# A change to a kernel

A Trainium2 kernel in raw Bass. Each change is traced through the code before it is run; then its result is given, and at the end why.

## The inputs

From the reference program:

~~~python
D_MODEL = 1024
BATCH = 1
SEQ = 256
DEPTH = 1
CHUNK = 64
EPS = 1e-6
GLA_HEADS = 4
GLA_DK = 128
GLA_DV = 128
GLA_LOWRANK = 16
GLA_TAU = 16.0
GLA_QK = GLA_HEADS * GLA_DK
GLA_V = GLA_HEADS * GLA_DV
SGU_GROUPS = 4
SGU_GROUP_DIM = 128
SGU_BLOCK = 128
SGU_W = SGU_GROUPS * SGU_GROUP_DIM
PEER_HEADS = 8
PEER_DKEY = 256
PEER_NKEYS = 128
PEER_TOPK = 16
PEER_EXPERTS = PEER_NKEYS * PEER_NKEYS
PEER_TOKEN_BLOCK = 128
IN_COLS = (GLA_QK, GLA_QK, GLA_V, GLA_V, GLA_LOWRANK, SGU_W, SGU_W, D_MODEL, D_MODEL)
IN_WIDTH = sum(IN_COLS)
ATTN_HEADS = 8
ATTN_QK_DIM = 32
ATTN_V_DIM = 2 * ATTN_QK_DIM
ATTN_WIDTH = ATTN_HEADS * ATTN_V_DIM
Q_BLOCK = 128
SSM_HEADS = 16
SSM_HEAD_DIM = 64
SSM_WIDTH = SSM_HEADS * SSM_HEAD_DIM
SSM_GROUPS = 2
SSM_HEADS_PER_GROUP = SSM_HEADS // SSM_GROUPS
SSM_STATE = 128
CONV_WIDTH = 4
CHUNK_2 = 128
MIX_WIDTH = ATTN_WIDTH + SSM_WIDTH
D_FF = 2816
Q_COLS = ATTN_HEADS * 2 * ATTN_QK_DIM
K_COLS = ATTN_HEADS * 2 * ATTN_QK_DIM
def setup_inputs(seed=0):
    out = dict(first_inputs(seed))
    for name, value in second_inputs(seed + 1).items():
        if name != "x":
            out[name + "_2"] = value
    return out
def setup_inputs(seed=0):
    import zlib
    import numpy as np
    out = dict(_drawn_inputs(seed))
    spreads = {}
    factors = {'gla_norm_g': 7.925,
     'sgu_ln_g': 11.824,
     'sgu_ln_b': 11.82,
     'sgu_b': 8.311,
     'lambda_q1_2': 8.0,
     'lambda_k1_2': 6.248,
     'lambda_k2_2': 45.925,
     'attn_subln_g_2': 3.068,
     'conv_b_2': 3.429,
     'ffn2_post_g_2': 3.571,
     'norm2_g': 2.829}
    for name, (base, spread) in spreads.items():
        noise = np.random.default_rng([zlib.crc32(name.encode()), seed]).standard_normal(out[name].shape)
        drawn = base * np.exp(spread * noise) if base else spread * noise
        out[name] = __import__('jax').numpy.asarray(drawn.astype(out[name].dtype))
    for name, factor in factors.items():
        out[name] = (out[name] * factor).astype(out[name].dtype)
    return out
~~~

## The kernel

This version passes the check below. Parts that the changes do not touch are left out, as marked.

~~~python
import math
from contextlib import ExitStack
import concourse.bass as bass
from concourse import mybir
P = 128
T, D = 256, 1024
NT, NK = T // P, D // P
RING = 3
PART = 1024
ITEM = 2 * PART
NBUF = 3
EPS = 1e-6
GLA_H, GLA_TAU, CH = 4, 16.0, 64
LOWR = 16
# ... lines 15 to 20 stand in the diff
AT_H, AT_D, AT_V = 8, 32, 64
LAMBDA_INIT = 0.8 - 0.6 * math.exp(0.0)
# ... lines 23 to 29 left out
EXP0 = 2 * len(PANELS1)
FFA0 = EXP0 + P
FFI = 3 * NF // 2
MIX0 = FFA0 + FFI
RAW2 = MIX0 + 2 * 8
# ... lines 35 to 41 stand in the diff
S_FFA = S_EXP + 2 * P
S_MIX = S_FFA + 3 * NF
S_XB, S_ZZ = S_MIX + 12, S_MIX + 24
S_WM = S_MIX + 32
S_FFB = S_WM + 8
S_END = S_FFB + 3 * NF
# ... lines 48 to 56 left out
_parts, _counted = 0, 0
# ... lines 58 to 90 left out
def _wide(name, count, order=range(4)):
# ... lines 92 to 106 left out
assert _parts == S_EXP
for _n in range(EARLY):
# ... lines 109 to 115 stand in the diff
_part(other=("a_used", P - 1)), _part(main="ex3")
_use(*[(f"ex{i}", "dve") for i in range(4)])
# ... lines 118 to 138 left out
assert _parts == S_WM
_wide("wm", 8)
assert _parts == S_FFB
FFB_COUNT = _counted
# ... lines 143 to 149 stand in the diff
           ("xs", 4), ("bm", 1), ("pt", 6), ("att", 2), ("ssm", 4), ("ffb", 4)]
T_AT, _n = {}, 0
# ... lines 152 to 154 left out
STREAMS = {"n1": (0, "norm1"), "ya": (0, "gla"), "yb": (4, None), "mg": (0, None), "n2": (0, "norm2"),
# ... lines 156 to 164 left out
def program(nc, x, panels1, experts, ffa, panels2, ffb, cols, conv_cols, w_low, w_gate_up, w_sgu, k12, w_dt,
            row_ln, row_post, row_small, row_lam, out):
    f32 = mybir.dt.float32
    u32 = mybir.dt.uint32
# ... lines 169 to 174 left out
    with ctx:
        def sb(name, shape, dt=f32):
            return ctx.enter_context(nc.sbuf_tensor(name, shape, dt))
        def sem(name):
            return ctx.enter_context(nc.semaphore(name))
        raw = sb("raw", [P, RING, ITEM])
        whi = sb("whi", [P, NBUF, PART], f32r)
        wlo = sb("wlo", [P, NBUF, PART], f32r)
# ... lines 183 to 188 left out
        i1T, i2T, gT = sel[:, 0], sel[:, 1], sel[:, 2]
        ident = sb("ident", [P, P])
        iota = HAl[:, 0, 0:P]
# ... lines 192 to 195 left out
        ps = ctx.enter_context(nc.psum_tensor("ps", [P, 8, 512], f32))
# ... lines 197 to 201 left out
        class Cut:
            def __init__(self, at=0):
                self.at = at
            def __call__(self, *dims):
                n = math.prod(dims)
                v = arena[:, self.at:self.at + n]
                self.at += n
                assert self.at <= P * T - 64, self.at
                if len(dims) == 2:
                    v = v.rearrange("p (a b) -> p a b", a=dims[0])
# ... lines 212 to 218 stand in the diff
        Kk, V, R, SU, SV = (cut(NT, 512) for _ in range(5))
        GA, GB = cut(NT, D), cut(NT, D)
        L, ZA, O, OSQ = (cut(NT, 512) for _ in range(4))
        ST = cut(4, GLA_H, P)
        QT = cut(4, T)
        LNG, LNB = cut(512), cut(512)
# ... lines 225 to 230 stand in the diff
        WL = cut(NK, LOWR)
        DEC = cut(16)
        BNS, MV = cut(NT, 6), cut(NT, 2)
        assert cut.at <= TAIL_AT
        cut = Cut(TAIL_AT)
        XB1 = cut(NK * T // 2).bitcast(bf16).rearrange("p (k t) -> p k t", k=NK)
        WB1 = cut(NBUF * PART // 2).bitcast(bf16).rearrange("p (b n) -> p b n", b=NBUF)
        IOTA = cut(P)
# ... lines 239 to 256 stand in the diff
        XRAW = cut(XC, T + CONVW - 1)
        XBC = cut(XC, T)
        Z = cut(NT, D)
        AQ, AK = cut(4, T), cut(4, T)
        AV = cut(NT, 512)
        XS_AT = cut.at
        XS, XD = cut(NT, D), cut(NT, D)
# ... lines 264 to 281 left out
        cut = Cut(XS_AT)
        XB2 = cut(NK * T // 2).bitcast(bf16).rearrange("p (k t) -> p k t", k=NK)
        WB2 = cut(NBUF * PART // 2).bitcast(bf16).rearrange("p (b n) -> p b n", b=NBUF)
# ... lines 285 to 287 left out
        TA = [TA0, Cut(at_aout)(SSM_H, P)]
# ... lines 289 to 291 left out
        ASQ = prf[:, 3072:4096].rearrange("p (t n) -> p t n", t=NT)
        SSQ = prf[:, 4096:6144].rearrange("p (t n) -> p t n", t=NT)
# ... lines 294 to 305 stand in the diff
        x_in = [sem(f"x_in{tt}") for tt in range(NT)]
        cols_in, low_in, consts_in, rows_in = sem("cols_in"), sem("low_in"), sem("consts_in"), sem("rows_in")
        final_in, post_in, mix_in, out_done = sem("final_in"), sem("post_in"), sem("mix_in"), sem("out_done")
        pool_const, pool_const2 = sem("pool_const"), sem("pool_const2")
        dve_step, act_step, dve_hidden = sem("dve_step"), sem("act_step"), sem("dve_hidden")
        main_done = sem("main_done")
        main_read = {"act": sem("main_read_act"), "dve": sem("main_read_dve")}
        t_done = sem("t_done")
        t_read = [sem("t_read_0"), sem("t_read_1")]
        norm_sq, norm_ms, norm_sd, norm_out = sem("norm_sq"), sem("norm_ms"), sem("norm_sd"), sem("norm_out")
        x_new, x_half = sem("x_new"), sem("x_half")
        gla_abs, gla_ln, gla_l, gla_e = sem("gla_abs"), sem("gla_ln"), sem("gla_l"), sem("gla_e")
        gla_kd, gla_state = sem("gla_kd"), sem("gla_state")
        head_ms, head_sd = sem("head_ms"), sem("head_sd")
        ya_ready, vn_ready, yb_ready, merged, masked = (sem("ya_ready"), sem("vn_ready"), sem("yb_ready"),
# ... lines 321 to 326 stand in the diff
        small_split = sem("small_split")
        gu_done, silu_done, fa_ready, fa_used = sem("gu_done"), sem("silu_done"), sem("fa_ready"), sem("fa_used")
        dt_abs, dt_ln, ad_ready = sem("dt_abs"), sem("dt_ln"), sem("ad_ready")
        conv_out, conv_silu = sem("conv_out"), sem("conv_silu")
        lam_sum, lam_exp = sem("lam_sum"), sem("lam_exp")
        att_max, att_exp, att_a, att_y = sem("att_max"), sem("att_exp"), sem("att_a"), sem("att_y")
        ta_ready, xd_ready, xskip_ready, xds_ready = (sem("ta_ready"), sem("xd_ready"), sem("xskip_ready"),
                                                      sem("xds_ready"))
        w_ready, ssm_gated, ssm_sq, ssm_y = sem("w_ready"), sem("ssm_gated"), sem("ssm_sq"), sem("ssm_y")
# ... lines 336 to 342 left out
        def read_out(eng, name):
            i = MAIN_AT[name]
            who = MAIN[i][1]
            eng.wait_ge(main_read[who], reads_upto(i, who))
# ... lines 347 to 355 left out
        def t_read_wait(eng, i):
            for stage, pairs in TSTAGES:
                j = i - T_AT[stage]
                if 0 <= j < pairs:
                    if stage in STREAMS:
                        eng.wait_ge(xt_lo, STREAM_AT[stage] + j + 1)
                    else:
                        before = sum(1 for s2, n2 in TSTAGES if s2 not in STREAMS for k in range(n2)
                                     if T_AT[s2] + k <= i and (T_AT[s2] + k) % 2 == i % 2)
                        eng.wait_ge(t_read[i % 2], before)
        def t_read_all(eng, stage, pairs):
            last = T_AT[stage] + pairs - 1
            for i in ((last, last - 1) if pairs > 1 else (last,)):
                t_read_wait(eng, i)
        def t_mine(who, stage, pairs):
            return [j for j in range(pairs) if (T_AT[stage] + j) % 2 == who]
# ... lines 372 to 378 stand in the diff
                eng.wait_ge(main_done, MAIN_AT[n] + 1)
            else:
# ... lines 381 to 403 stand in the diff
        def _(sp):
            for tt in range(NT):
                sp.dma_start(X[:, tt, :], x[0, P * tt:P * tt + P, :]).then_inc(x_in[tt], 16)
            sp.dma_start(C[:, :], cols).then_inc(cols_in, 16)
            sp.dma_start(WL, w_low).then_inc(low_in, 16)
            def wait_item_used(item):
                if item in (RAW2, RAW2 + 1):
                    sp.wait_ge(raw_used, item - RAW2 + 1)
                else:
# ... lines 413 to 438 stand in the diff
                load(MIX0 + j, panels2[j])
            stream(FFB0, FFI, ffb, S_FFB)
            for tt, (done, n) in enumerate(((x_half, 4), (x_new, 6))):
                sp.wait_ge(done, n)
                sp.dma_start(out[0, P * tt:P * tt + P, :], X[:, tt, :]).then_inc(out_done, 16)
            sp.wait_ge(out_done, 16 * NT)
        @block.gpsimd
        def _(pool):
            pool.iota(IOTA, pattern=[[1, P]], base=0, channel_multiplier=0,
                      allow_small_or_imprecise_dtypes=True).then_inc(pool_const, 1)
            pool.memset(ident[:, :], 0.0).then_inc(pool_const, 1)
            pool.memset(MDEC, 1.0).then_inc(pool_const, 1)
            pool.memset(C2, 1.0).then_inc(pool_const, 1)
            pool.memset(ALR[0:32, :], 1.0).then_inc(pool_const, 1)
            pool.wait_ge(pool_const, 5)
            pool.affine_select(out=ident[:, :], in_=ident[:, :], compare_op=ALU.not_equal, fill=1.0, base=0,
                               pattern=[[-1, P]], channel_multiplier=1).then_inc(pool_const, 1)
            pool.affine_select(out=MDEC, in_=MDEC, compare_op=ALU.is_gt, fill=0.0, base=0,
                               pattern=[[-1, P]], channel_multiplier=1).then_inc(pool_const, 1)
            pool.wait_ge(pool_const, 7)
            pool.affine_select(out=MDEC[:, 0:CH], in_=MDEC[:, 0:CH], compare_op=ALU.is_ge, fill=0.0, base=CH - 1,
                               pattern=[[0, CH]], channel_multiplier=-1).then_inc(pool_const, 1)
            pool.affine_select(out=C2[:, 0:1], in_=C2[:, 0:1], compare_op=ALU.is_ge, fill=0.0, base=CH - 1,
                               pattern=[[0, 1]], channel_multiplier=-1).then_inc(pool_const, 1)
            pool.affine_select(out=C2[:, 1:2], in_=C2[:, 1:2], compare_op=ALU.is_ge, fill=0.0, base=-CH,
                               pattern=[[0, 1]], channel_multiplier=1).then_inc(pool_const, 1)
            pool.wait_ge(rows_in, 16 * 3)
# ... lines 466 to 473 stand in the diff
            pool.memset(MGT, 1.0).then_inc(pool_const2, 1)
            pool.memset(XRAW[:, :, 0:CONVW - 1], 0.0).then_inc(pool_const2, 1)
            pool.iota(DB[:, 0:P], pattern=[[1, P]], base=0, channel_multiplier=-1,
                      allow_small_or_imprecise_dtypes=True).then_inc(pool_const2, 1)
            pool.iota(DB[:, P:384], pattern=[[1, T]], base=-P, channel_multiplier=-1,
# ... lines 479 to 488 left out
            pool.wait_ge(part_lo, S_ZZ)
# ... lines 490 to 515 left out
        def _(pe):
# ... lines 517 to 536 left out
            def chunk_in(k):
# ... lines 538 to 542 left out
                        pe.wait_ge(xt_b, B_STREAMS[stage] + (k - STREAMS[stage][0]) // 2 + 1)
# ... lines 544 to 550 stand in the diff
                    last = products(out, (wh[:, k], wl[:, k]), (XTh[:, k], XTl[:, k], x3[:, k]), False,
# ... lines 552 to 559 stand in the diff
                        pe.matmul(out[:, T:], wl[:, k], XTh[:, k], start=False, stop=False)
                    last = pe.matmul(out, wh[:, k], XT[:, k], start=k == 0, stop=k == NK - 1)
                    if k < NK - 1:
                        pe.matmul(out[:, T:], wl[:, k], XTh[:, k], start=False, stop=False)
                return last
            def v_part(outs, p, acts, start, stop, order=range(4)):
                last = []
                for i in order:
# ... lines 568 to 574 stand in the diff
            def wide_panel(names, p, chunks, start=True, order=range(4)):
                for n, k in enumerate(chunks):
                    stop = n == len(chunks) - 1
                    pe.wait_ge(part_lo, p + n + 1)
# ... lines 579 to 586 left out
            def by_token(names, p):
                for name in names:
                    claim(pe, name)
                for j in range(4):
                    pe.wait_ge(part_lo, p + j + 1)
                    for tt in range(NT):
                        t = slice(P * tt, P * tt + P)
                        for q in range(2):
                            k, c = 2 * j + q, slice(512 * q, 512 * q + 512)
# ... lines 596 to 602 stand in the diff
                    if j < 3:
                        last.then_inc(part_used, 1)
            def by_feature(names, p):
                for c in range(2 * len(names)):
                    if c % 2 == 0:
                        claim(pe, names[c // 2])
                    pe.wait_ge(part_lo, p + c + 1)
                    u_part(bank(names[c // 2])[:, T * (c % 2):T * (c % 2) + T], p + c)\
                        .then_inc(main_done if c % 2 else part_used, 1)
            def raw_panel(names, items, acts):
# ... lines 613 to 620 stand in the diff
                                last = pe.matmul(bank(names[2 * tt + hf]), acts[2 * j + k][:, P * tt:P * tt + P],
# ... lines 622 to 625 left out
            pe.wait_ge(pool_const, 6)
            transposes("n1", tiles(XN, NK), norm=0)
# ... lines 628 to 689 left out
            transposes("ya", tiles(O, 4))
# ... lines 691 to 698 left out
            transposes("yb", tiles(SU, 4))
# ... lines 700 to 702 left out
            transposes("mg", tiles(XN, NK), by_half=merged)
# ... lines 704 to 706 left out
            transposes("n2", tiles(XN, NK), norm=1)
# ... lines 708 to 721 left out
            def hidden(p, b):
                u_part(ps[:, 4 + b, 0:T], p).then_inc(h_done, 1)
            def hidden_wide(p, b):
                u_wide(ps[:, 4 + b], p).then_inc(h_done, 1)
            for n in range(UN):
                pe.wait_ge(part_lo, S_EXP + n + 1)
# ... lines 728 to 760 stand in the diff
                pe.wait_ge(h_sum, n + (1 - EARLY))
                hidden_wide(u, b)
                output(n, u + 1, n * 2 + (S_EXP + 4), b)
            def output(n, p, lo, b, start=False, stop=False):
                pe.wait_ge(part_lo, lo)
# ... lines 766 to 921 left out
        def _(act):
            steps = [0]
            parts = [0]
            def split_to(p):
                for q in range(parts[0], p + 1):
                    round_part(act, q)
                parts[0] = max(parts[0], p + 1)
# ... lines 929 to 1021 left out
            for h in range(PEER_H + 1):
# ... lines 1023 to 1026 left out
                if h:
                    b = take(f"sc{h - 1}")
                    read_done(act.activation(SC[:, 2 * h - 2:2 * h].rearrange("p a t k -> p (a t k)"), b, ACT.Copy))
            def early_gelu(n, b):
                act.wait_ge(h_done, n + 1)
                act.activation(G[:, n, :], ps[:, 4 + b, 0:T], ACT.Gelu_apprx_tanh).then_inc(gelu_done, 1)
# ... lines 1033 to 1050 stand in the diff
            act.activation(gT, t_bank("idx", 1)[:, 0:T], ACT.Copy).then_inc(t_read[1], 1)
            t_read_wait(act, T_AT["idx"] + 1)
# ... lines 1053 to 1075 stand in the diff
            split_to(S_PRE + UN - 1)
# ... lines 1077 to 1085 stand in the diff
                expert_gelu(n, n % 2)
# ... lines 1087 to 1097 stand in the diff
            expert_gelu(P - 2, 0)
            split_to(S_EXP + 2 * P - 1)
            expert_gelu(P - 1, 1)
            split_to(S_FFA + 1)
# ... lines 1102 to 1104 left out
            act.dma_start(PG, row_post[1:2, :].broadcast_to([P, D])).then_inc(post_in, 16)
# ... lines 1106 to 1112 left out
            def feed_forward(s0, base):
# ... lines 1114 to 1122 left out
                with act.Fori(1, NF // 2 - 1, 1) as i:
                    for s in range(2):
# ... lines 1125 to 1138 stand in the diff
                split_to(s0 + 3 * NF - 2)
                silu(NF - 2, 0)
# ... lines 1141 to 1150 left out
            act.dma_start(PG, row_post[2:3, :].broadcast_to([P, D])).then_inc(post_in, 16)
# ... lines 1152 to 1224 left out
            act.dma_start(PG, row_post[3:4, :].broadcast_to([P, D])).then_inc(post_in, 16)
# ... lines 1226 to 1230 left out
        def _(dve):
            steps = [0]
# ... lines 1233 to 1239 stand in the diff
                for end in (S_PRE, S_WM, S_END):
                    if p < end:
# ... lines 1242 to 1258 left out
            def norm_mean(i, parts):
                dve.wait_ge(norm_sq, sum(NORM_PARTS[:i + 1]))
                src = nst[:, i % 2, 0:2]
                if parts == 4:
                    s = nst[:, i % 2, 0:4].rearrange("p (t h) -> p t h", t=2)
                    src = nst[:, i % 2, 4:6]
# ... lines 1265 to 1300 left out
            def turned(stage, pairs, dst, gain=None):
                for j in t_mine(0, stage, pairs):
                    turned_pair(stage, j)
                    for q in range(2):
                        k = 2 * j + q
                        src = t_bank(stage, j)[:, T * q:T * q + T]
# ... lines 1307 to 1481 left out
            for side, (rank, dst) in enumerate(((IA, I1S), (IB, I2S))):
                rank = rank.rearrange("p t (h k) -> p (t h) k", h=PEER_H)
                idf = IDF.rearrange("p t (h s) k -> p (t h) s k", s=2)[:, :, side, :]
                for j in range(TOPK):
                    ins = dve.scalar_tensor_tensor(PICK[:, j, :].rearrange("p (n k) -> p n k", k=TOPK), rank, float(j),
                                                   idf[:, :, j:j + 1].broadcast_to(ranks3), ALU.is_equal, ALU.mult)
                link(ins)
# ... lines 1489 to 1505 stand in the diff
            t_read_wait(dve, T_AT["idx"] + 1)
            def gate_times(g, b):
                dve.wait_ge(gate_out, g + 1)
# ... lines 1509 to 1539 stand in the diff
                dve.tensor_copy(HAh[:, b, :], G[:, n, :]).then_inc(dve_hidden, 1)
                dve.wait_ge(dve_hidden, n + 1)
                dve.tensor_tensor(HAl[:, b, :], G[:, n, :], HAh[:, b, :].bitcast(f32), ALU.subtract).then_inc(a_ready, 1)
            for n in range(UN):
                early_hidden(n, n % 2, wait_used=(n >= 2))
                split_to(S_PRE + n + 1)
            with dve.Fori(1, EARLY // UN, 1) as i:
                for s in range(UN):
# ... lines 1548 to 1554 stand in the diff
                dve.wait_ge(h_done, n + 1)
                dve.tensor_reduce(HID[:, b, :], ps[:, 4 + b].rearrange("p (a t) -> p t a", a=2), AX, ALU.add)\
                   .then_inc(h_sum, 1)
            def expert_gate(n, b):
                dve.wait_ge(gelu_done, n + 1)
                dve.wait_ge(a_ready, n)
                dve.tensor_tensor(HAf, HID[:, b, :], G[:, n, :], ALU.mult).then_inc(dve_hidden, 1)
# ... lines 1562 to 1565 left out
                dve.tensor_tensor(HAl[:, b, :], HAf, HAh[:, b, :].bitcast(f32), ALU.subtract).then_inc(a_ready, 1)
            hidden_sum(EARLY, 0)
            for n in range(EARLY, EARLY + UN):
                split_to(S_EXP + 2 + 2 * n)
                hidden_sum(n + 1, (n + 1) % 2)
                expert_gate(n, n % 2)
                split_to(S_EXP + 3 + 2 * n)
            with dve.Fori(1, (P - 2 - EARLY) // UN, 1) as i:
                for s in range(UN):
# ... lines 1575 to 1582 stand in the diff
            parts[0] = S_EXP + 2 * P - 2
            split_to(S_EXP + 2 * P - 2)
            hidden_sum(P - 1, 1)
            expert_gate(P - 2, 0)
            split_to(S_EXP + 2 * P - 1)
# ... lines 1588 to 1604 left out
            def feed_forward(s0, base):
# ... lines 1606 to 1633 left out
                with dve.Fori(1, NF // 2 - 1, 1) as i:
                    for s in range(2):
                        f, p = i * 2 + s, s0 + 2 + 3 * s
# ... lines 1637 to 1644 stand in the diff
                parts[0] = s0 + 3 * NF - 4
# ... lines 1646 to 1804 left out
def kernel(**inputs):
# ... lines 1806 to 1829 left out
    experts = items(np.concatenate([u[:EARLY], v[:EARLY], u[EARLY:EARLY + 2], between, v[-2:]]))
# ... lines 1831 to 1868 left out
~~~

## The check

Each version is built for the chip and then run in the instruction-level simulator with its race detector on. The run must end, and the outputs must be finite and agree with the reference within bounds. A version can fail by a data race, a semaphore race, a deadlock, NaN or inf, wrong values, a read of memory that it has not written, or a refusal by the build. The simulator fills memory that was never written with NaN and refuses most reads of bytes that still belong to an earlier tile.

## Change 1, to the kernel above

~~~diff
--- before.py
+++ after.py
@@ -15,6 +15,7 @@
 PEER_H, TOPK, NKEYS = 8, 16, 128
 ONES = 8
 BY_ACT = 6
+FOUR = 4
 NEG = -3.0e38
 FF = 2816
 NF = FF // P
@@ -35,7 +36,9 @@
 FFB0 = RAW2 + 2 * 3
 ITEMS = FFB0 + FFI
 S_WA, S_WB, S_WO, S_WQ, S_EXP = (4 * n for n in (10, 11, 12, 14, 18))
-EARLY = 24
+FIRST, BESIDE = 28, 32
+EARLY = FIRST + BESIDE
+S_G = S_EXP + FIRST
 S_PRE = S_EXP + EARLY
 S_LATE = S_EXP + 2 * EARLY
 UN = 2 * NBUF
@@ -109,7 +112,7 @@
     _part(other=("h_done", _n + 1))
 for _n in range(EARLY):
     _part(other=("a_used", _n + 1))
-assert _parts == S_LATE and EARLY % UN == 0 and (P - 2 - EARLY) % UN == 0
+assert _parts == S_LATE and BESIDE % FOUR == 0 and EARLY % UN == 0 and (P - 2 - EARLY) % UN == 0
 _part(other=("h_done", EARLY + 1)), _part(other=("h_done", EARLY + 2))
 for _n in range(EARLY, P - 2):
     _part(other=("h_done", _n + 3)), _part(other=("a_used", _n + 1))
@@ -143,7 +146,19 @@
 _feed_forward(NF, "fb")
 assert _parts == S_END
 MAIN_AT = {name: i for i, (name, _) in enumerate(MAIN)}
-T_PART = {"n1": -1, "ya": S_WA - 1, "yb": S_WA + 3, "mg": S_WO - 1, "n2": S_WQ - 1, "idx": S_PRE - 1,
+I_G, I_PRE = EXP0 + FIRST // 2, EXP0 + EARLY // 2
+def ring_of(n, turn, two, three):
+    if n < two:
+        return n % turn
+    if n < three:
+        return (two + (n - two) % 2) % turn
+    return (two + (n - three)) % turn
+PART_BUF = [ring_of(p, NBUF, S_G, S_PRE) for p in range(S_END)]
+ITEM_SLOT = [ring_of(i, RING, I_G, I_PRE) for i in range(ITEMS)]
+SPARE_BUF, SPARE_SLOT = (S_G + 2) % NBUF, (I_G + 2) % RING
+def before_in(ring, n):
+    return next((m for m in range(n - 1, -1, -1) if ring[m] == ring[n]), None)
+T_PART = {"n1": -1, "ya": S_WA - 1, "yb": S_WA + 3, "mg": S_WO - 1, "n2": S_WQ - 1, "idx": S_G - 2,
           "ffa": S_FFA - 1, "mix": S_MIX - 1, "xs": S_WM - 1, "bm": S_WM - 1, "pt": S_WM - 1, "att": S_WM - 1,
           "ssm": S_WM, "ffb": S_FFB - 1}
 TSTAGES = [("n1", 4), ("ya", 2), ("yb", 2), ("mg", 4), ("n2", 4), ("idx", 2), ("ffa", 4), ("mix", 4),
@@ -212,7 +227,8 @@
                 if len(dims) == 3:
                     v = v.rearrange("p (a b c) -> p a b c", a=dims[0], b=dims[1])
                 return v
-        QP_AT = 24000
+        QP_AT = 2 * D
+        CONST_AT = 28096
         TAIL_AT = 29440
         cut = Cut()
         XN = cut(NT, D)
@@ -225,6 +241,7 @@
         WS = cut(4, P)
         cut = Cut(QP_AT)
         QP = cut(16, T)
+        cut = Cut(CONST_AT)
         MDEC, WG, ALR = cut(P), cut(512), cut(T)
         C2 = cut(2)
         KS = cut(2, P)
@@ -239,18 +256,20 @@
         cut = Cut(EARLY * T)
         SC = cut(16, NT, P)
         CAND = cut(NT, PEER_H, 256)
+        VAL = cut(NT, 16, TOPK)
+        BEST = cut(NT, P)
+        IDX = cut(NT, 16, TOPK).bitcast(u32)
+        CI = cut(NT, P).bitcast(u32)
+        PST = cut(NT, PEER_H)
+        assert cut.at <= CONST_AT
+        cut = Cut(EARLY * T)
         PICK = cut(TOPK * NT * P // 2).bitcast(bf16).rearrange("p (j n) -> p j n", j=TOPK)
-        VAL = cut(NT, 16, TOPK)
         IDF = cut(NT, 16, TOPK)
-        BEST = cut(NT, P)
         GS = cut(NT, P)
         IA, IB = cut(NT, P), cut(NT, P)
         I1S, I2S = cut(NT, P), cut(NT, P)
-        IDX = cut(NT, 16, TOPK).bitcast(u32)
-        CI = cut(NT, P).bitcast(u32)
         CIA = cut(NT, P).bitcast(u32)
-        PST = cut(NT, PEER_H)
-        assert cut.at <= QP_AT
+        assert cut.at <= EARLY * T + 16 * NT * P
         G = arena[:, :].rearrange("p (c t) -> p c t", c=P)
         cut = Cut()
         XN2 = cut(NT, D)
@@ -294,12 +313,8 @@
         MIXA = AQ
         HID, HAf = sel[:, 0:2], sel[:, 2]
         FG = XBC.rearrange("p c t -> p (c t)")[:, 0:D]
-        ones_item = EXP0 + EARLY // 2 + 2
-        ones_slot = ones_item % RING
-        b1 = (S_PRE + 1) % NBUF
-        ONE1 = whi[:, b1:b1 + 2].rearrange("p b (j c) -> p b j c", j=ONES)
-        HOT2 = wlo[:, b1:b1 + 2].rearrange("p b (j c) -> p b j c", j=ONES)
-        ONE2 = raw[:, ones_slot].rearrange("p (b j c) -> p b j c", b=2, j=ONES)
+        ONE1 = [t[:, SPARE_BUF].rearrange("p (j c) -> p j c", j=ONES) for t in (whi, wlo)]
+        ONE2 = raw[:, SPARE_SLOT].rearrange("p (b j c) -> p b j c", b=2, j=ONES)
         slot_ready = [sem(f"slot_ready{s}") for s in range(RING)]
         part_hi, part_lo, part_used = sem("part_hi"), sem("part_lo"), sem("part_used")
         raw_used, xt_hi, xt_lo, xt_b = sem("raw_used"), sem("xt_hi"), sem("xt_lo"), sem("xt_b")
@@ -321,6 +336,7 @@
                                                         sem("merged"), sem("masked"))
         top_shift, top_exp, sel_ready = sem("top_shift"), sem("top_exp"), sem("sel_ready")
         hot_ready, one_ready, one_scaled = sem("hot_ready"), sem("one_ready"), sem("one_scaled")
+        beside_ones, beside_done = sem("beside_ones"), sem("beside_done")
         gate_mm, gate_out, gate_mul = sem("gate_mm"), sem("gate_out"), sem("gate_mul")
         h_sum, gate_sum = sem("h_sum"), sem("gate_sum")
         h_done, gelu_done, a_ready, a_used = sem("h_done"), sem("gelu_done"), sem("a_ready"), sem("a_used")
@@ -372,7 +388,12 @@
         def item_of(p):
             return p // 2 if p < S_WM else p // 2 + 2
         def half(item, h):
-            return raw[:, item % RING, PART * h:PART * h + PART]
+            return raw[:, ITEM_SLOT[item], PART * h:PART * h + PART]
+        def buf(p):
+            return PART_BUF[p]
+        def wait_loaded(eng, item, more=0):
+            nth = ITEM_SLOT[:item + 1].count(ITEM_SLOT[item])
+            eng.wait_ge(slot_ready[ITEM_SLOT[item]], more + 16 * nth)
         def wait_part_used(eng, p):
             kind, n = PART_END[p]
             if kind == "main":
@@ -381,23 +402,23 @@
                 eng.wait_ge({"part_used": part_used, "h_done": h_done, "a_used": a_used, "gu_done": gu_done,
                              "fa_used": fa_used}[kind], n)
         def round_part(act, p):
-            act.wait_ge(slot_ready[item_of(p) % RING], 16 * (item_of(p) // RING + 1))
+            wait_loaded(act, item_of(p))
             if p >= NBUF:
-                wait_part_used(act, p - NBUF)
-            act.activation(whi[:, p % NBUF, :], half(item_of(p), p % 2), ACT.Copy).then_inc(part_hi, 1)
+                wait_part_used(act, before_in(PART_BUF, p))
+            act.activation(whi[:, buf(p), :], half(item_of(p), p % 2), ACT.Copy).then_inc(part_hi, 1)
         def pooled(p):
-            return S_WQ <= p < S_PRE or S_ZZ <= p < S_WM
+            return S_WQ <= p < S_G or S_ZZ <= p < S_WM
         def low_weights(p):
             if pooled(p):
-                return (WB1 if p < S_FFA else WB2)[:, p % NBUF, :]
-            return wlo[:, p % NBUF, :]
+                return (WB1 if p < S_FFA else WB2)[:, buf(p), :]
+            return wlo[:, buf(p), :]
         def third_acts(p):
             if pooled(p):
                 return XB1 if p < S_FFA else XB2
             return XTh
         def rest_part(eng, p):
             eng.wait_ge(part_hi, p + 1)
-            eng.tensor_tensor(low_weights(p), half(item_of(p), p % 2), whi[:, p % NBUF, :].bitcast(f32),
+            eng.tensor_tensor(low_weights(p), half(item_of(p), p % 2), whi[:, buf(p), :].bitcast(f32),
                               ALU.subtract).then_inc(part_lo, 1)
         block = ctx.enter_context(nc.Block())
         @block.sync
@@ -413,26 +434,35 @@
                     p = 2 * (item if item < RAW2 else item - 2) + 1
                     sp.wait_ge(part_lo, p + 1)
             def load(item, src):
-                if item >= RING:
-                    wait_item_used(item - RING)
-                sp.dma_start(raw[:, item % RING, :], src).then_inc(slot_ready[item % RING], 16)
+                before = before_in(ITEM_SLOT, item)
+                if before is not None:
+                    wait_item_used(before)
+                sp.dma_start(raw[:, ITEM_SLOT[item], :], src).then_inc(slot_ready[ITEM_SLOT[item]], 16)
             for j in range(EXP0):
                 load(j, panels1[j])
             def stream(item0, count, src, split0):
                 for j in range(RING):
-                    if item0 + j == ones_item:
+                    if item0 == I_PRE and ITEM_SLOT[item0 + j] == SPARE_SLOT:
                         sp.wait_ge(gate_mm, T // ONES)
                     load(item0 + j, src[j])
                 turns = (count - RING) // RING
                 with sp.Fori(0, turns, 1) as i:
                     for s in range(RING):
                         sp.wait_ge(part_lo, i * (2 * RING) + (split0 + 2 * s + 2))
-                        sp.dma_start(raw[:, (item0 + s) % RING, :], src[i * RING + (RING + s)])\
-                          .then_inc(slot_ready[(item0 + s) % RING], 16)
+                        slot = ITEM_SLOT[item0 + s]
+                        sp.dma_start(raw[:, slot, :], src[i * RING + (RING + s)]).then_inc(slot_ready[slot], 16)
                 for j in range(RING * (turns + 1), count):
                     load(item0 + j, src[j])
-            stream(EXP0, EARLY // 2, experts, S_EXP)
-            stream(EXP0 + EARLY // 2, P - EARLY // 2, experts[EARLY // 2:], S_PRE)
+            stream(EXP0, FIRST // 2, experts, S_EXP)
+            beside = experts[FIRST // 2:]
+            for j in range(2):
+                load(I_G + j, beside[j])
+            with sp.Fori(0, BESIDE // 4 - 1, 1) as i:
+                for s in range(2):
+                    slot = ITEM_SLOT[I_G + s]
+                    sp.wait_ge(part_lo, i * 4 + (S_G + 2 * s + 2))
+                    sp.dma_start(raw[:, slot, :], beside[i * 2 + (2 + s)]).then_inc(slot_ready[slot], 16)
+            stream(I_PRE, P - EARLY // 2, experts[EARLY // 2:], S_PRE)
             sp.dma_start(FG, row_post[0:1, :].broadcast_to([P, D])).then_inc(final_in, 16)
             stream(FFA0, FFI, ffa, S_FFA)
             for j in range(FFB0 - MIX0):
@@ -466,8 +496,10 @@
             for g in range(4):
                 pool.affine_select(out=WS[:, g, 0:CH], in_=WS[:, g, 0:CH], compare_op=ALU.is_ge, fill=0.0,
                                    base=CH - 1, pattern=[[0, CH]], channel_multiplier=-1).then_inc(masked, 1)
+            pool.wait_ge(merged, 4)
+            pool.memset(G[:, FIRST:EARLY, :], 1.0).then_inc(beside_ones, 1)
             pool.wait_ge(part_lo, S_WQ)
-            for p in range(S_WQ, S_PRE):
+            for p in range(S_WQ, S_G):
                 rest_part(pool, p)
             pool.wait_ge(x_new, 2)
             pool.memset(MLE, 1.0).then_inc(pool_const2, 1)
@@ -544,7 +576,7 @@
                 if stage and k + 1 == STREAMS[stage][0] + 2 * dict(TSTAGES)[stage]:
                     chunks_of[0] = None
             def u_part(out, p):
-                wh = whi[:, p % NBUF].rearrange("p (k e) -> p k e", k=NK)
+                wh = whi[:, buf(p)].rearrange("p (k e) -> p k e", k=NK)
                 wl, x3 = low_weights(p).rearrange("p (k e) -> p k e", k=NK), third_acts(p)
                 for k in range(NK):
                     chunk_in(k)
@@ -552,8 +584,8 @@
                                     k == 0, k == NK - 1)
                 return last
             def u_wide(out, p):
-                wh = whi[:, p % NBUF].rearrange("p (k e) -> p k e", k=NK)
-                wl = wlo[:, p % NBUF].rearrange("p (k e) -> p k e", k=NK)
+                wh = whi[:, buf(p)].rearrange("p (k e) -> p k e", k=NK)
+                wl = wlo[:, buf(p)].rearrange("p (k e) -> p k e", k=NK)
                 for k in range(NK):
                     chunk_in(k)
                     if k == NK - 1:
@@ -568,7 +600,7 @@
                     tt, hf = i // 2, i % 2
                     t, c = slice(P * tt, P * tt + P), slice(512 * hf, 512 * hf + 512)
                     last.append(products(outs[i], tuple(a[:, t] for a in acts),
-                                         (whi[:, p % NBUF, c], wlo[:, p % NBUF, c]), True, start, stop))
+                                         (whi[:, buf(p), c], wlo[:, buf(p), c]), True, start, stop))
                 return last
             def hidden_acts(b):
                 return HAh[:, b], HAl[:, b], HAh[:, b]
@@ -596,7 +628,7 @@
                             chunk_in(k)
                             last = products(bank(names[tt]),
                                             (XTh[:, k, t], XTl[:, k, t], third_acts(p + j)[:, k, t]),
-                                            (whi[:, (p + j) % NBUF, c], low_weights(p + j)[:, c]), True,
+                                            (whi[:, buf(p + j), c], low_weights(p + j)[:, c]), True,
                                             k == 0, k == NK - 1)
                         if j == 3:
                             last.then_inc(main_done, 1)
@@ -613,8 +645,8 @@
                 for name in names:
                     claim(pe, name)
                 for j, item in enumerate(items):
-                    pe.wait_ge(slot_ready[item % RING], 16 * (item // RING + 1))
-                    w = raw[:, item % RING, :].rearrange("p (c n) -> p c n", n=512)
+                    wait_loaded(pe, item)
+                    w = raw[:, ITEM_SLOT[item], :].rearrange("p (c n) -> p c n", n=512)
                     for tt in range(NT):
                         for hf in range(2):
                             for k in range(2):
@@ -728,33 +760,47 @@
                 if n >= 2:
                     pe.wait_ge(gelu_done, n - 1)
                 hidden(S_EXP + n, n % 2)
-            with pe.Fori(1, EARLY // UN, 1) as i:
+            with pe.Fori(1, FIRST // UN, 1) as i:
                 for s in range(UN):
                     pe.wait_ge(part_lo, i * UN + (S_EXP + s + 1))
                     pe.wait_ge(gelu_done, i * UN + (s - 1))
                     hidden(S_EXP + s, s % 2)
+            for n in range(FIRST // UN * UN, FIRST):
+                pe.wait_ge(part_lo, S_EXP + n + 1)
+                pe.wait_ge(gelu_done, n - 1)
+                hidden(S_EXP + n, n % 2)
             pe.wait_ge(sel_ready, 1)
             transposes("idx", [s[:, tt, :] for s in (I1S, I2S, GS) for tt in range(NT)])
             def gate_products(b):
                 for j in range(ONES):
                     last = pe.matmul(ps[:, 4 + 2 * b + j // 4, P * (j % 4):P * (j % 4) + P],
-                                     ONE1[:, b, j, :].bitcast(f32), ONE2[:, b, j, :], start=True, stop=True)
+                                     ONE1[b][:, j, :].bitcast(f32), ONE2[:, b, j, :], start=True, stop=True)
                 last.then_inc(gate_mm, 1)
-            pe.wait_ge(gelu_done, EARLY)
-            for g in range(2):
+            def beside(g, s):
+                pe.wait_ge(part_lo, g + (S_G + 1))
+                pe.wait_ge(beside_done, g - 1)
+                u_part(ps[:, s % 2, 0:T], S_G + s).then_inc(h_done, 1)
                 pe.wait_ge(one_ready, g + 1)
                 pe.wait_ge(one_scaled, g + 1)
-                gate_products(g)
-            with pe.Fori(1, T // (2 * ONES), 1) as pair:
-                g = pair * 2
-                for b in range(2):
-                    pe.wait_ge(one_ready, g + (b + 1))
-                    pe.wait_ge(one_scaled, g + (b + 1))
-                    pe.wait_ge(gate_out, g + (b - 1))
-                    pe.wait_ge(gate_mul, g + (b - 1))
-                    gate_products(b)
+                pe.wait_ge(gate_out, g - 1)
+                pe.wait_ge(gate_mul, g - 1)
+                gate_products(s % 2)
+            pe.wait_ge(gelu_done, FIRST)
+            for g in range(FOUR):
+                if g < 2:
+                    pe.wait_ge(part_lo, S_G + g + 1)
+                    u_part(ps[:, g, 0:T], S_G + g).then_inc(h_done, 1)
+                    pe.wait_ge(one_ready, g + 1)
+                    pe.wait_ge(one_scaled, g + 1)
+                    gate_products(g)
+                else:
+                    beside(g, g)
+            with pe.Fori(1, BESIDE // FOUR, 1) as i:
+                for s in range(FOUR):
+                    beside(i * FOUR + s, s)
             pe.wait_ge(gate_out, T // ONES)
             pe.wait_ge(gate_mul, T // ONES)
+            pe.wait_ge(beside_done, BESIDE)
             exps = [bank(f"ex{i}") for i in range(4)]
             def expert(n, u, b):
                 pe.wait_ge(part_lo, n * 2 + (S_EXP + 3))
@@ -1033,18 +1079,18 @@
             for n in range(UN):
                 split_to(S_EXP + n + 2)
                 early_gelu(n, n % 2)
-            with act.Fori(1, EARLY // UN - 1, 1) as i:
+            with act.Fori(1, FIRST // UN - 1, 1) as i:
                 for s in range(UN):
                     n, p = i * UN + s, S_EXP + s + 2
-                    act.wait_ge(slot_ready[item_of(p) % RING], i * 16 + 16 * (item_of(p) // RING + 1))
+                    wait_loaded(act, item_of(p), i * 16)
                     act.wait_ge(h_done, n)
-                    act.activation(whi[:, p % NBUF, :], half(item_of(p), p % 2), ACT.Copy).then_inc(part_hi, 1)
+                    act.activation(whi[:, buf(p), :], half(item_of(p), p % 2), ACT.Copy).then_inc(part_hi, 1)
                     early_gelu(n, s % 2)
-            parts[0] = S_PRE - UN + 2
-            for n in range(EARLY - UN, EARLY):
-                split_to(min(S_EXP + n + 2, S_PRE - 1))
+            turned_to = (FIRST // UN - 1) * UN
+            parts[0] = S_EXP + turned_to + 2
+            for n in range(turned_to, FIRST):
+                split_to(S_EXP + n + 2)
                 early_gelu(n, n % 2)
-            split_to(S_PRE)
             act.wait_ge(top_shift, 1)
             act.activation(GS, GS, ACT.Exp).then_inc(top_exp, 1)
             turned_pair("idx", 1)
@@ -1053,23 +1099,35 @@
             def gate_scale(g, b):
                 act.wait_ge(hot_ready, g + 1)
                 for j in range(BY_ACT):
-                    last = act.activation(ONE2[:, b, j, :], HOT2[:, b, j, :].bitcast(f32), ACT.Copy,
+                    last = act.activation(ONE2[:, b, j, :], ONE2[:, b, j, :], ACT.Copy,
                                           scale=gT[:, bass.ds(g * ONES + j, 1)])
                 last.then_inc(one_scaled, 1)
             def gate_copy(g, b):
                 act.wait_ge(gate_mm, g + 1)
                 src = ps[:, 4 + 2 * b:6 + 2 * b, :].rearrange("p k (j c) -> p c (k j)", j=4)
                 act.activation(G[:, EARLY:, bass.ds(g * ONES, ONES)], src[:, EARLY:], ACT.Copy).then_inc(gate_out, 1)
-            act.wait_ge(part_lo, S_PRE)
+            def beside_gelu(g, b):
+                act.wait_ge(h_done, g + (FIRST + 1))
+                act.activation(ps[:, b, 0:T], ps[:, b, 0:T], ACT.Gelu_apprx_tanh).then_inc(gelu_done, 1)
             gate_scale(0, 0)
-            gate_scale(1, 1)
-            gate_copy(0, 0)
-            with act.Fori(1, T // (2 * ONES), 1) as pair:
-                g = pair * 2
-                for b in range(2):
-                    gate_scale(g + b, b)
-                    gate_copy(g + (b - 1), 1 - b)
-            gate_copy(T // ONES - 1, 1)
+            split_to(S_G + 1)
+            for g in range(1, FOUR):
+                beside_gelu(g - 1, (g - 1) % 2)
+                split_to(S_G + g + 1)
+                gate_copy(g - 1, (g - 1) % 2)
+                gate_scale(g, g % 2)
+            with act.Fori(1, BESIDE // FOUR, 1) as i:
+                for s in range(FOUR):
+                    g, p = i * FOUR + s, S_G + s + 1
+                    beside_gelu(g - 1, (s - 1) % 2)
+                    wait_loaded(act, item_of(p), i * 32)
+                    act.wait_ge(h_done, g + FIRST)
+                    act.activation(whi[:, buf(p), :], half(item_of(p), p % 2), ACT.Copy).then_inc(part_hi, 1)
+                    gate_copy(g - 1, (s - 1) % 2)
+                    gate_scale(g, s % 2)
+            parts[0] = S_PRE + 1
+            beside_gelu(BESIDE - 1, 1)
+            gate_copy(BESIDE - 1, 1)
             def expert_gelu(n, b):
                 act.wait_ge(h_sum, n + (1 - EARLY))
                 act.activation(HID[:, b, :], HID[:, b, :], ACT.Gelu_apprx_tanh).then_inc(gelu_done, 1)
@@ -1077,9 +1135,9 @@
             with act.Fori(1, EARLY // UN, 1) as i:
                 for s in range(UN):
                     n, p = i * UN + s, S_PRE + s
-                    act.wait_ge(slot_ready[item_of(p) % RING], i * 16 + 16 * (item_of(p) // RING + 1))
+                    wait_loaded(act, item_of(p), i * 16)
                     act.wait_ge(a_used, n - 2)
-                    act.activation(whi[:, p % NBUF, :], half(item_of(p), p % 2), ACT.Copy).then_inc(part_hi, 1)
+                    act.activation(whi[:, buf(p), :], half(item_of(p), p % 2), ACT.Copy).then_inc(part_hi, 1)
             parts[0] = S_LATE
             for n in range(EARLY, EARLY + UN):
                 split_to(S_EXP + 3 + 2 * n)
@@ -1087,11 +1145,11 @@
             with act.Fori(1, (P - 2 - EARLY) // UN, 1) as i:
                 for s in range(UN):
                     n, p = i * UN + (EARLY + s), S_LATE + 2 + 2 * s
-                    act.wait_ge(slot_ready[item_of(p) % RING], i * (2 * 16) + 16 * (item_of(p) // RING + 1))
+                    wait_loaded(act, item_of(p), i * (2 * 16))
                     act.wait_ge(a_used, n - 1)
-                    act.activation(whi[:, p % NBUF, :], half(item_of(p), 0), ACT.Copy).then_inc(part_hi, 1)
+                    act.activation(whi[:, buf(p), :], half(item_of(p), 0), ACT.Copy).then_inc(part_hi, 1)
                     act.wait_ge(h_done, n + 2)
-                    act.activation(whi[:, (p + 1) % NBUF, :], half(item_of(p), 1), ACT.Copy).then_inc(part_hi, 1)
+                    act.activation(whi[:, buf(p + 1), :], half(item_of(p), 1), ACT.Copy).then_inc(part_hi, 1)
                     expert_gelu(n, s % 2)
             parts[0] = S_EXP + 2 * P - 2
             split_to(S_EXP + 2 * P - 2)
@@ -1125,14 +1183,14 @@
                         f, p = i * 2 + s, s0 + 2 + 3 * s
                         for j in range(3):
                             q = p + j
-                            act.wait_ge(slot_ready[item_of(q) % RING], i * 16 + 16 * (item_of(q) // RING + 1))
+                            wait_loaded(act, item_of(q), i * 16)
                             if j == 0:
                                 act.wait_ge(part_used, f + (counted + 1))
                             elif j == 1:
                                 act.wait_ge(gu_done, f + (base + 1))
                             else:
                                 act.wait_ge(fa_used, f + used)
-                            act.activation(whi[:, q % NBUF, :], half(item_of(q), q % 2), ACT.Copy)\
+                            act.activation(whi[:, buf(q), :], half(item_of(q), q % 2), ACT.Copy)\
                                .then_inc(part_hi, 1)
                         silu(f, s)
                 parts[0] = s0 + 3 * NF - 4
@@ -1233,7 +1291,7 @@
             parts = [0]
             def split_to(p):
                 for q in range(parts[0], p + 1):
-                    if not (S_WQ <= q < S_PRE or S_ZZ <= q < S_WM):
+                    if not pooled(q):
                         rest_part(dve, q)
                 parts[0] = max(parts[0], p + 1)
             def limit(p):
@@ -1489,17 +1547,16 @@
                 for n in (8, 4, 2):
                     link(dve.tensor_tensor(PICK[:, 0:n, :], PICK[:, 0:n, :], PICK[:, n:2 * n, :], ALU.add))
                 link(dve.tensor_tensor(dst.rearrange("p t k -> p (t k)"), PICK[:, 0, :], PICK[:, 1, :], ALU.add))
+            dve.wait_ge(pool_const, 1)
+            dve.tensor_copy(iota, IOTA)
+            split_to(S_G)
             dve.wait_ge(top_exp, 1)
             pst = PST.rearrange("p t h -> p (t h)")
             link(dve.tensor_reduce(pst, gs, AX, ALU.add))
             link(dve.reciprocal(pst, pst))
             dve.tensor_tensor(gs, gs, pst.unsqueeze(2).broadcast_to([P, NT * PEER_H, TOPK]), ALU.mult)\
                .then_inc(sel_ready, 1)
-            dve.wait_ge(gelu_done, EARLY)
-            split_to(S_PRE)
             turned_pair("idx", 0)
-            dve.wait_ge(pool_const, 1)
-            dve.tensor_copy(iota, IOTA)
             dve.tensor_copy(i1T, t_bank("idx", 0)[:, 0:T])
             link(dve.tensor_copy(i2T, t_bank("idx", 0)[:, T:2 * T]))
             dve.sem_inc(t_read[0], 1)
@@ -1509,31 +1566,51 @@
                 src = ps[:, 4 + 2 * b:6 + 2 * b, :].rearrange("p k (j c) -> p c (k j)", j=4)[:, 0:EARLY]
                 early = G[:, 0:EARLY, bass.ds(g * ONES, ONES)]
                 dve.tensor_tensor(early, early, src, ALU.mult).then_inc(gate_mul, 1)
+            def beside_times(g, b, m):
+                dve.wait_ge(gelu_done, g + (FIRST + 1))
+                dve.wait_ge(gate_mul, g + 1)
+                slot = G[:, FIRST + m, :] if isinstance(m, int) else G[:, bass.ds(m + FIRST, 1), :].squeeze(1)
+                dve.tensor_tensor(slot, slot, ps[:, b, 0:T], ALU.mult).then_inc(beside_done, 1)
+            def hots(out, idx, g, n):
+                shape = [P, n, P]
+                return dve.tensor_tensor(out, iota.bitcast(f32).unsqueeze(1).broadcast_to(shape),
+                                         idx[:, bass.ds(g * ONES, n)].unsqueeze(2).broadcast_to(shape),
+                                         ALU.is_equal)
             def one_hots(g, b, first=False):
-                def hots(out, idx, n):
-                    shape = [P, n, P]
-                    return dve.tensor_tensor(out, iota.bitcast(f32).unsqueeze(1).broadcast_to(shape),
-                                             idx[:, bass.ds(g * ONES, n)].unsqueeze(2).broadcast_to(shape),
-                                             ALU.is_equal)
-                hots(HOT2[:, b, 0:BY_ACT, :], i2T, BY_ACT).then_inc(hot_ready, 1)
-                hots(ONE1[:, b], i1T, ONES)
+                hots(ONE2[:, b, 0:BY_ACT, :], i2T, g, BY_ACT).then_inc(hot_ready, 1)
+                hots(ONE1[b], i1T, g, ONES)
                 if not first:
-                    gate_times(g + (-2), b)
+                    dve.wait_ge(beside_done, g - 1)
+                    gate_times(g - 1, 1 - b)
                 for j in range(BY_ACT, ONES):
                     t1 = bass.ds(g * ONES + j, 1)
                     ins = dve.tensor_scalar(ONE2[:, b, j, :], iota.bitcast(f32), i2T[:, t1], gT[:, t1], ALU.is_equal,
                                             ALU.mult)
                 ins.then_inc(one_ready, 1)
-            for g in range(2):
-                one_hots(g, g, first=True)
-            with dve.Fori(1, T // (2 * ONES), 1) as pair:
-                g = pair * 2
-                for b in range(2):
-                    dve.wait_ge(gate_mm, g + (b - 1))
-                    one_hots(g + b, b)
-            for b in range(2):
-                gate_times(T // ONES - 2 + b, b)
+            dve.wait_ge(beside_ones, 1)
+            for g in range(FOUR):
+                split_to(S_G + g)
+                if g >= 2:
+                    dve.wait_ge(gate_mm, g - 1)
+                one_hots(g, g % 2, first=g == 0)
+                if g:
+                    beside_times(g - 1, (g - 1) % 2, g - 1)
+            with dve.Fori(1, BESIDE // FOUR, 1) as i:
+                for s in range(FOUR):
+                    g, p = i * FOUR + s, S_G + s
+                    dve.wait_ge(part_hi, g + (S_G + 1))
+                    dve.tensor_tensor(wlo[:, buf(p), :], half(item_of(p), p % 2), whi[:, buf(p), :].bitcast(f32),
+                                      ALU.subtract).then_inc(part_lo, 1)
+                    dve.wait_ge(gate_mm, g - 1)
+                    one_hots(g, s % 2)
+                    beside_times(g - 1, (s - 1) % 2, g - 1)
+            parts[0] = S_PRE
+            split_to(S_PRE)
+            dve.wait_ge(beside_done, BESIDE - 1)
+            gate_times(BESIDE - 1, 1)
+            beside_times(BESIDE - 1, 1, BESIDE - 1)
             dve.wait_ge(gate_mul, T // ONES)
+            dve.wait_ge(beside_done, BESIDE)
             def early_hidden(n, b, wait_used=True):
                 if wait_used:
                     dve.wait_ge(a_used, n - 1)
@@ -1548,7 +1625,7 @@
                     n, p = i * UN + s, S_PRE + s + 1
                     early_hidden(n, s % 2)
                     dve.wait_ge(part_hi, n + (S_PRE + 2))
-                    dve.tensor_tensor(wlo[:, p % NBUF, :], half(item_of(p), p % 2), whi[:, p % NBUF, :].bitcast(f32),
+                    dve.tensor_tensor(wlo[:, buf(p), :], half(item_of(p), p % 2), whi[:, buf(p), :].bitcast(f32),
                                       ALU.subtract).then_inc(part_lo, 1)
             parts[0] = S_LATE + 1
             def hidden_sum(n, b):
@@ -1575,8 +1652,8 @@
                     n, p = i * UN + (EARLY + s), S_LATE + 2 + 2 * s
                     for j in range(2):
                         dve.wait_ge(part_hi, n * 2 + (S_EXP + 3 + j))
-                        dve.tensor_tensor(wlo[:, (p + j) % NBUF, :], half(item_of(p), j),
-                                          whi[:, (p + j) % NBUF, :].bitcast(f32), ALU.subtract).then_inc(part_lo, 1)
+                        dve.tensor_tensor(wlo[:, buf(p + j), :], half(item_of(p), j),
+                                          whi[:, buf(p + j), :].bitcast(f32), ALU.subtract).then_inc(part_lo, 1)
                         if j == 0:
                             hidden_sum(n + 1, (s + 1) % 2)
                             expert_gate(n, s % 2)
@@ -1637,8 +1714,8 @@
                         for j in range(3):
                             q = p + j
                             dve.wait_ge(part_hi, f * 3 + (s0 + 3 + j))
-                            dve.tensor_tensor(wlo[:, q % NBUF, :], half(item_of(q), q % 2),
-                                              whi[:, q % NBUF, :].bitcast(f32), ALU.subtract).then_inc(part_lo, 1)
+                            dve.tensor_tensor(wlo[:, buf(q), :], half(item_of(q), q % 2),
+                                              whi[:, buf(q), :].bitcast(f32), ALU.subtract).then_inc(part_lo, 1)
                             if j == 0:
                                 gate_add(f, s)
                         times_up(f, s)
~~~

### Trace

1. Hunks in order:
- Constants: FIRST=28, BESIDE=32, EARLY=60, S_EXP=72, S_G=100, S_PRE=132, S_LATE=192, plus asserts.
- `PART_BUF`/`ITEM_SLOT` replace the modulo. EXP0=36, so I_G=50 and I_PRE=66.
- Arena: `QP_AT` moves to 2048, constants stay at 28096, routing scratch moves to 15360 with a second overlay.
- `ONE1`/`ONE2` move to the spare buffer and slot; `HOT2` is gone. New semaphores are `beside_ones`, `beside_done`.
- Helpers `half`, `buf`, `wait_loaded`, `round_part`; `pooled` now ends at S_G.
- SP: first stream, a two-slot beside loop, then the late stream.
- Pool: a memset of `G[:, 28:60]`.
- PE: `beside` uses banks 0/1 for hidden products and 4 to 7 for gate products.
- ACT: early loop, in-place scale, `beside_gelu`, the beside loop, later loops by `wait_loaded`.
- DVE: `split_to(S_G)` moved early, `beside_times`, the new gate loop, later renames.

2. Asserts. 32%4=0, 60%6=0, 128-2-60=66 and 66%6=0. All hold.

3. Ring tables. Parts below 100 use p%3. Parts 100..131 alternate (100+0)%3=1 and 2, with spare buffer 0. Parts 132, 133, 134 use 1, 2, 0. Items 50..65 alternate slots 2 and 0, with spare slot 1. Items 66, 67, 68 use 2, 0, 1. Neighbours at the seams (130 and 132 in buffer 1, 64 and 66 in slot 2) are linked by `before_in`.

4. Arena. EARLY*T=15360. SC 4096, CAND 4096, VAL 512, BEST 256, IDX 512, CI 256 and PST 16 end at 25104, below 28096. The second overlay is PICK 2048, IDF 512, GS 256, IA/IB 512, I1S/I2S 512, CIA 256, which sum to 4096. That meets its assert with equality. `CONST_AT` 28096 equals the old 24000+4096, so constants do not move.

5. QP at 2048..6144 lies under G slots 8..23. Could `early_gelu` overwrite QP while PE reads it? ACT takes every `sc` bank in `for h in range(PEER_H + 1)` before the first gelu, so the score products are finished. Who else reads QP stands in omitted lines.

6. Pool memset covers 7168..15360: GA, GB, L, ZA, O, OSQ. `pool.wait_ge(merged, 4)` follows the merge that feeds `transposes("mg", ..., by_half=merged)`, and PE's `ya` transposes of O precede it. Whether a later norm uses one of these as scratch is not printed.

7. Spare storage. `ONE1[0]` is `whi` buffer 0, last used by part 99. DVE passes `top_exp`, which ACT issues after gelu 27, so h_done was 28. `ONE2` is raw slot 1, last holding item 49. Item 68 reloads it after `sp.wait_ge(gate_mm, T // ONES)`, which is 32.

8. Handover of `part_lo`. Pool splits parts 56..99 and DVE splits 100. Is DVE's increment behind Pool's? Formerly `dve.wait_ge(gelu_done, EARLY)` stood before the handover. Now `split_to(S_G)` comes before `dve.wait_ge(top_exp, 1)` and waits only for part_hi 101. ACT raises that after h_done 26, which proves part_lo 98. Pool's parts 98 and 99 are not covered by the printed lines. A DVE increment could in principle meet PE's wait for 99 or 100. In practice DVE arrives after long selection work, so this is possible rather than certain.

9. SP beside loop. The prologue loads items 50 (slot 2) and 51 (slot 0). Trip i=0: s=0 waits part_lo 102 and loads 52 into slot 2; s=1 waits 104 and loads 53 into slot 0. Trip i=1: s=0 waits part_lo 106 and loads 54 into slot 2. The last trip, i=6, waits 126 and 128 and loads 64 and 65. One trip advances four parts, two items, hence one load per slot: +16 per slot per trip.

10. ACT prologue of the same phase. The early loop ends with `split_to(S_EXP + 27 + 2)`, which is part 101. Then g=1, 2, 3 split parts 102, 103, 104. Part 104 is item 52, whose wait counts slot 2 correctly through `ITEM_SLOT[:item + 1].count`. With N the count at item 50, the target is 16(N+1). Item 52 is loaded after part_lo 102, which DVE supplies at `split_to(S_G + 1)`. This proceeds.

11. ACT loop, first trip i=1, s=0: p=S_G+1=101 stands for actual part 105, item 52. The line is `wait_loaded(act, item_of(p), i * 32)`. item_of(101)=50 in slot 2, so the target is 16N+32=16(N+2). Is i*32 the right stride? Items 50, 52, 54 raise slot 2 to 16N, 16(N+1), 16(N+2). The needed value is 16(N+1), while the wait asks for item 54.

12. Can item 54 arrive? SP needs part_lo 106 first. The 106th increment is DVE's split of part 105, at i=1, s=1: `dve.wait_ge(part_hi, g + (S_G + 1))` with g=5 gives 106. The 106th `part_hi` increment is ACT's activation directly behind the wait in question. Parts 100..104 are the only ones rounded, so part_hi stays at 105. ACT waits for SP, SP for DVE, DVE for ACT.

13. Stride check against the other loops. The FIRST loop advances 6 parts = 3 items over 3 slots, with i*16, which is right. The late loop advances 12 parts = 6 items over 3 slots, with i*32, also right. The beside loop has 2 items over 2 slots, so only 16 matches. At i=7 the target would exceed the eight beside loads of a slot as well.

14. Remaining places. PE beside: g=2 needs beside_done 1, which DVE gives at g=1 through `beside_times(0, 0, 0)`. That needs gelu_done 29 from ACT's `beside_gelu(0, 0)` and gate_mul 1 from `gate_times(0, 0)`, so the order closes. `beside_times` multiplies one SBUF and one PSUM input, which is legal. `beside_gelu` writes fp32 PSUM in place, also legal.

15. Weighing. The handover in step 8 is a possible semaphore race, dependent on a slow Pool. The cycle in steps 11 and 12 holds on every schedule, since the load it waits for depends on the instruction behind the wait. The forecast is that the run stops in the first looped beside trip with ACT, SP and DVE waiting on one another.

Verdict before the run: it deadlocks (chance of passing: 3 in 100).

### Result

The version failed with a semaphore race.

~~~text
SemaphoreRace: DVE (I-7577) increments semaphore 104:part_lo from 100 to 101 and is not ordered after PE (I-2442)'s wait for it >= 99, which can be met by Pool (I-526) (incremented it to 99) and also by this update: on hardware the wait may pass after either.
~~~

## Trying a fix

Step 8: DVE (I-7577) raises part_lo from 100 to 101 at `split_to(S_G)`, behind neither PE (I-2442)'s wait for 99 nor Pool (I-526)'s increment. DVE must first wait for Pool's 100. Steps 11 and 12 add a stride fault: `i * 32` must be `i * 16`.

~~~diff
--- before.py
+++ after.py
@@ -1121,5 +1121,5 @@
                     g, p = i * FOUR + s, S_G + s + 1
                     beside_gelu(g - 1, (s - 1) % 2)
-                    wait_loaded(act, item_of(p), i * 32)
+                    wait_loaded(act, item_of(p), i * 16)
                     act.wait_ge(h_done, g + FIRST)
                     act.activation(whi[:, buf(p), :], half(item_of(p), p % 2), ACT.Copy).then_inc(part_hi, 1)
@@ -1550,4 +1550,5 @@
             dve.wait_ge(pool_const, 1)
             dve.tensor_copy(iota, IOTA)
+            dve.wait_ge(part_lo, S_G)
             split_to(S_G)
             dve.wait_ge(top_exp, 1)
~~~

The wait for 100 puts DVE's increment behind all the increments that waits for 99 and 100 count. It adds no cycle, since no printed line makes parts 56 to 99 wait for later DVE work. With 16 per trip the last looped load wait reaches item 66, which needs only part_lo 130. The risk left is a hazard in the new arena layout against lines not printed, such as QP or the early memset. Chance of passing: 77 in 100.

The patched version passed the check.

The pass confirms the two edits together. Neither ran alone, so the stride edit rests on the trace's arithmetic, and the patched version was not run on a chip. The `part_lo` wait cures the race. It gives up only DVE's freedom to split part 100 while Pool still splits parts up to 99, and the rest of the change stays. The printed lines show no other handover to mend.

## Why change 1 failed

A wait for a count is safe from an increment that comes after the wait, or after the increments that the wait counted. This is the check's rule, and here DVE's increment came after neither. Before the change `dve.wait_ge(gelu_done, EARLY)`, ahead of `split_to(S_PRE)`, gave that order.

A chip could be harmed (not run). With Pool at 98, DVE's increment makes 99, and PE reads the `WB1` part that Pool has not written. The Trainium skill's overview says engines synchronise only through semaphores.

The trace in hindsight. Step 15 went wrong in making the race depend on a slow Pool and in forecasting that the run would stop at the deadlock; the cycle that it describes is real. Step 8 had the exact hole but softened it with "DVE arrives after long selection work". That is timing, not an order. The message reports an unordered pair even though the count already stood at 100, so the race did not depend on a slow Pool in the run.

Program order also settled which fault came first. `split_to(S_G)` precedes `top_exp`, `sel_ready` and the gate loop, while the deadlock needs trip i=1 of ACT's beside loop.

The second fault, in steps 11 to 13, recounts correctly, but no run shows that deadlock, since the race was reported instead. The patched version does not have it: its stride of 16 asks at i=7, s=3 for 16(N+8), which is the load of item 66.

To carry over. When a change moves the point where one engine takes over incrementing a shared counting semaphore, check for each wait that the new writer's increment could meet that the increment is ordered after that wait, or after the increments that the wait counts. Either order is enough. An expected arrival time gives neither, and a handover that comes earlier in program order is weighed before a deadlock in a later loop.
